# A change to a kernel

A Trainium2 kernel in raw Bass. Each change is traced through the code before it is run; then its result is given, and at the end why.

## The inputs

From the reference program:

~~~python
D_MODEL = 1024
BATCH = 1
SEQ = 512
DEPTH = 2
N_A = DEPTH // 2
N_B = DEPTH - N_A
N_VRES = max(N_A - 1, 0)
HEAD_DIM = 64
N_HEADS = D_MODEL // HEAD_DIM
D_FF = 4 * D_MODEL
DECAY_LORA = 64
AAA_LORA = 64
MV_LORA = 32
GATE_LORA = 160
Q_BLOCK = 128
N_MOD = 6
NORM_EPS = 1e-6
GN_EPS = 64e-5
L2_EPS = 1e-12
CTX_LEN = 256
GRID_W = 64
N_MIXERS = 2
EXPAND = 2
D_INNER = EXPAND * D_MODEL
MLSTM_HEADS = 4
MLSTM_HEAD_DIM = D_INNER // MLSTM_HEADS
CHUNK = 64
CONV_K = 3
FOURIER_GROUPS = 8
FOURIER_GROUP_DIM = D_INNER // FOURIER_GROUPS
N_MLSTM_LAYERS = (DEPTH + 1) // 2
N_FOURIER_LAYERS = DEPTH // 2
LAST_MLSTM = ((DEPTH - 1) // N_MIXERS) * N_MIXERS
EPS = 1e-6
H = MLSTM_HEADS
DH = MLSTM_HEAD_DIM
_drawn_inputs = setup_inputs
def setup_inputs(seed=0):
    out = dict(first_inputs(seed))
    for name, value in second_inputs(seed + 1).items():
        if name != "x":
            out[name + "_2"] = value
    return out
def setup_inputs(seed=0):
    import zlib
    import numpy as np
    out = dict(_drawn_inputs(seed))
    spreads = {}
    factors = {'rw_w1': 8.0,
     'rw_w2': 8.0,
     'rw_kk': 3.925,
     'rw_ka': 3.745,
     'rw_lnw': 4.175,
     'rw_lnb': 6.234,
     'kv_norm_g': 8.0,
     'kv_mod_b': 8.0,
     'kv_kg': 8.0,
     'fx_qg': 8.0,
     'm_conv_b_2': 2.97,
     'm_b_i_2': 8.0}
    for name, (base, spread) in spreads.items():
        noise = np.random.default_rng([zlib.crc32(name.encode()), seed]).standard_normal(out[name].shape)
        drawn = base * np.exp(spread * noise) if base else spread * noise
        out[name] = __import__('jax').numpy.asarray(drawn.astype(out[name].dtype))
    for name, factor in factors.items():
        out[name] = (out[name] * factor).astype(out[name].dtype)
    return out
~~~

## The kernel

This version passes the check below. Parts that the changes do not touch are left out, as marked.

~~~python
from contextlib import ExitStack
import numpy as np
import concourse.bass as bass
from concourse import mybir
F32 = mybir.dt.float32
F32R = mybir.dt.float32r
ACT = mybir.ActivationFunctionType
ALU = mybir.AluOpType
AX = mybir.AxisListType
ds = bass.ds
P = 128
T = 512
D = 1024
KT = D // P
# ... lines 15 to 19 left out
CH = 64
# ... lines 21 to 23 left out
RAW, SPL = 2, 2
NACC = 4
# ... lines 26 to 32 left out
def blocks(w, width=256, kt=8):
    w = np.asarray(w)
    rows, n = w.shape
# ... lines 36 to 44 left out
def stream(x):
    def mlp(i):
        up, down = x["mlp_up"][i], x["mlp_down"][i]
# ... lines 48 to 76 left out
    for h in range(4):
        c, after = slice(512 * h, 512 * (h + 1)), slice(512 * (h + 1), 512 * (h + 2))
        gate = np.zeros((1, P, 12, P), wif.dtype)
        for t in range(3):
            for d in range(2):
                part = wif[d, t, c].reshape(4, P, 8).transpose(1, 0, 2)
# ... lines 83 to 102 left out
def vectors(x):
# ... lines 104 to 116 left out
    v["kg"], v["qg"] = cols(np.tile(x["kv_kg"], 2)), cols(np.tile(x["fx_qg"][0], 2))
# ... lines 118 to 121 left out
    bias = np.zeros((P, 1), np.float32)
    for d in range(2):
        bias[64 * d:64 * d + 4, 0] = x["m_b_i_2"][0, d]
        bias[64 * d + 32:64 * d + 36, 0] = x["m_b_f_2"][0, d]
    v["bif"] = bias
# ... lines 127 to 129 left out
def constants():
    c = {}
    i = np.arange(P)
    same = i[:, None] // 64 == i[None] // 64
    c["ident"] = np.eye(P)
    c["ones"] = np.ones((P, P))
    c["head"] = same * 1.0
    t = np.arange(CH)
    c["mrec"] = np.concatenate([i[:, None] % CH < t[None], i[:, None] % CH <= t[None]], 1)
    c["eye"] = i[:, None] % CH == t[None]
# ... lines 140 to 145 stand in the diff
    c["zero"] = np.zeros((P, 1))
    c["epsg"] = np.full((P, 1), GN_EPS)
    return {k: np.asarray(v, np.float32) for k, v in c.items()}
def folded_channels():
    order = [np.concatenate([np.arange(P), [P], np.arange(2 * P - 1, P, -1)]) + 2 * P * g for g in range(ET // 2)]
    return np.concatenate(order)
def dft_tables():
    a = 2 * np.pi * (np.arange(256)[:, None] * np.arange(P + 1)[None] % 256) / 256
    sin = np.sin(a[:, :P])
    ch = np.concatenate([np.cos(a), sin], 1).reshape(2, P, HC).transpose(1, 0, 2)
    b = 2 * np.pi * (np.arange(T)[:, None] * np.arange(HC)[None] % T) / T
# ... lines 157 to 161 left out
def layout(x):
# ... lines 163 to 165 left out
    arrays = {
        "wst": np.concatenate([b for _, _, b in seq]),
        "vec": np.concatenate(list(vec.values()), 1),
        "con": np.concatenate(list(con.values()), 1),
# ... lines 170 to 180 left out
        at = 0
# ... lines 182 to 185 left out
class Dry:
# ... lines 187 to 189 left out
    tensor_copy = tensor_reduce = reciprocal = memset = dma_start = then_inc = wait_ge = nop = _same
    tensor_tensor_scan = affine_select = _same
class Engine:
    def __init__(self, book, name):
        self.book, self.name, self.latest = book, name, None
        self.made, self.took = {}, {}
    def up(self, sem):
        self.made[sem] = self.made.get(sem, 0) + 1
        self.latest = sem
        return sem, 1
# ... lines 200 to 207 left out
    def last(self):
        return self.latest, self.book.base.get(self.latest, 0) + self.made[self.latest]
    def need(self, sem, k=1):
        self.took[sem] = self.took.get(sem, 0) + k
        return sem, self.book.base.get(sem, 0) + self.took[sem]
    def again(self, sem):
        n = self.took.get(sem, 0)
        self.took[sem] = n + 1
        if isinstance(n, int) and n == 0:
            return []
        return [(sem, self.book.base.get(sem, 0) + n)]
    def loop(self, e, n, body):
# ... lines 220 to 223 left out
        def at(start, step, i):
            return {s: start.get(s, 0) + (i * step[s] if step[s] else 0) for s in step}
# ... lines 226 to 232 left out
        self.label, self.handle, self.base, self.made = label, handle, 0, 0
    def inc(self):
        self.made += 1
        return self.handle, 1
# ... lines 237 to 239 left out
    def at(self, n):
        return self.handle, self.base + n
class Book:
    def __init__(self, nc, ctx):
        self.nc, self.ctx, self.base, self.sems = nc, ctx, {}, {}
        self.spare, self.live, self.named = {}, [], []
        self.engines = [Engine(self, n) for n in ("pe", "act", "dve", "pool", "sp")]
    def sem(self, name):
        if name not in self.sems:
            self.sems[name] = self.ctx.enter_context(self.nc.semaphore(name))
        return self.sems[name]
    def flag(self, name):
        if name in self.spare or self.spare:
            s = self.spare.pop(name if name in self.spare else next(iter(self.spare)))
        else:
            again = sum(1 for n in self.named if n == name)
# ... lines 256 to 271 left out
def program(nc, A, out, plan, vat, cat):
    ctx = ExitStack()
    with ctx:
        book = Book(nc, ctx)
        PE, AC, VE, GP, SP = book.engines
        sem = book.sem
        signal = book.flag
        def fixed(name, shape, dt=F32):
            return ctx.enter_context(nc.sbuf_tensor(name, shape, dt))
# ... lines 281 to 299 left out
        def tiles(name, at, n=None, dt=F32, shape=None):
            shape = shape or [P, n, T]
            words = int(np.prod(shape[1:]))
            assert at * T + words <= NT * T, (name, at, words, NT)
            if name not in named:
                named[name] = nc.alloc_sbuf_tensor_at(name, shape, dt, offset=off0 + at * 2048)
            return named[name]
        ps = ctx.enter_context(nc.psum_tensor("ps", [P, 8, 512], F32))
        def V(name, i=None, n=1):
            at, width = vat[name]
            return vec[:, at:at + width] if i is None else vec[:, at + i:at + i + n]
        def C(name):
            at, width = cat[name]
            return con[:, at:at + width]
        ident, ones, head = C("ident"), C("ones"), C("head")
# ... lines 315 to 330 left out
        def settle(e):
            e.nop(nofuse=True)
# ... lines 333 to 395 left out
        acc_ready = sem("acc_ready")
        acc_free = [sem(f"acc_free{b}") for b in range(NACC)]
        turn = {"acc": 0, "banks": NACC}
# ... lines 399 to 485 left out
        def square(e, k, src, squared, summed, ring=None):
# ... lines 487 to 489 left out
        def square_sum(e, k, squared, summed, ring=None, to=7, n=4):
# ... lines 491 to 495 left out
        def root(e, rooted, at=7):
# ... lines 497 to 506 left out
        def norm_of_x(gain, shift, fresh=True):
# ... lines 508 to 557 left out
            def _(pool):
                for k, name in enumerate(LAGGED):
                    pool.memset(started[:, k:k + 1], 0.0).then_inc(*GP.up(sem(name)))
                pool.wait_ge(sem("con_loaded"), 16)
                split_weights(pool, SPL)
# ... lines 563 to 574 left out
            def _(pe):
                pe.wait_ge(sem("con_loaded"), 16)
                for k in range(KT):
                    square_sum(pe, k, squared, summed)
                spread_root(pe, inverted, spread)
# ... lines 580 to 609 left out
        with nc.Block() as block:
# ... lines 611 to 628 left out
            def _(sp):
                load_weights(sp, ahead(*rwkv_inputs)[0] - 1)
            @block.gpsimd
            def _(pool):
                split_weights(pool, ahead(*rwkv_inputs)[1] - 1)
# ... lines 634 to 673 left out
            def _(dve):
                def scale(k):
                    dve.scalar_tensor_tensor(x_sb[:, k], x_sb[:, k], coef[:, 0, k:k + 1], ps[:, 7], ALU.mult,
                                             ALU.mult).then_inc(*scaled.inc())
# ... lines 678 to 752 left out
                for n in range(2):
                    rr = slice(64 * n, 64 * n + 64)
# ... lines 755 to 772 left out
            def _(act):
# ... lines 774 to 777 left out
                def keep():
# ... lines 779 to 781 left out
                    act.activation(ps[:, 3 + parts_made[0] % 2], hpad[:, k, 1:], ACT.Copy,
                                   scale=stay[:, KT * j + k:KT * j + k + 1]).then_inc(*own_part.inc())
# ... lines 784 to 798 left out
                def hidden(x, func, hi, rows=slice(0, P)):
                    read_out(x, func, rows=rows)
                    act.wait_ge(*AC.last())
                    act.activation(hi, x, ACT.Copy).then_inc(*hid_high.inc())
                def hidden_half(n, func):
                    rr = slice(64 * n, 64 * n + 64)
                    hidden(hid[rr, 0], func, hidh[rr, 0], rr)
                def decays_of(g):
                    if g:
                        act.wait_ge(*keys_made.at(g))
                    act.activation(ps[:, 4], a_sb[:, g], ACT.Identity, bias=one_ka[:, g:g + 1],
                                   scale=V("pair", 5 * g + 1)).then_inc(*gain_made.inc())
# ... lines 811 to 815 left out
                    act.activation(ps[:, 7], r_sb[:, g], ACT.Copy).then_inc(*r_copied.inc())
                    c = cum[:, g % 2].rearrange("p (c t) -> p c t", t=CH)
                    act.activation(ep[:, g % 2, :, 1:], c, ACT.Exp, scale=-HALF).then_inc(*decays.inc())
                    act.activation(en[:, g % 2], cum[:, g % 2], ACT.Exp, scale=HALF).then_inc(*decays.inc())
# ... lines 820 to 827 left out
                for k in range(KT):
                    high(2)
                    read_out(r_sb[:, k], ACT.Copy)
# ... lines 831 to 833 left out
                hidden_half(1, ACT.Copy)
# ... lines 835 to 839 left out
                for k in range(KT):
                    high(1)
                    read_out(k_sb[:, k], ACT.Copy)
                    act.wait_ge(*AC.last())
                    if k >= 2:
                        act.wait_ge(*kk_summed.at(k - 1))
                    act.activation(ksq[:, k % 2], k_sb[:, k], ACT.Square, scale=kkw(k)).then_inc(*kk_squared.inc())
                for g in range(KT):
                    read_out(w_sb[:, g], ACT.Sigmoid, V("w0", g))
                    read_out(a_sb[:, g], ACT.Sigmoid, V("a0", g))
                    if g == 4:
                        act.wait_ge(*kk_summed.at(KT))
                        act.activation(kk_inv[:, 0], ps[:, 7, :64], ACT.Sqrt).then_inc(*kk_rooted.inc())
                decays_of(0)
                for g in range(KT):
# ... lines 855 to 861 stand in the diff
        tt = annex[:, 8:10].rearrange("p a (s t) -> p (a s) t", t=32)
        tn = annex[:, 10:12].rearrange("p a (s t) -> p (a s) t", t=32)
        tmp = annex[:, 12]
        t11 = [annex[:, 13:15].rearrange("p a t -> p (a t)"), arena[:, 69:71].rearrange("p a t -> p (a t)")]
        d_blk, d_inv, d_turn = (nc.dram_tensor(n, (2, P, 1024), F32, kind="Internal").ap()
# ... lines 867 to 913 left out
        before = {name: order[i - 7][0] for i, (name, _) in enumerate(order) if i >= 7}
        phase_start()
        with nc.Block() as block:
# ... lines 917 to 921 left out
            inverted, inv_out, inv_in = signal("blocks_inverted"), signal("inverse_out"), signal("inverse_in")
# ... lines 923 to 925 left out
            def rows(c2):
# ... lines 927 to 971 left out
            def _(pool):
# ... lines 973 to 975 left out
                for hf in HALVES:
                    pool.wait_ge(*blk_in.at(16 * (hf + 1)))
                    for s in range(1, 31):
                        n = 31 - s
                        part = tmp[:, :s * n].rearrange("p (i j) -> p i j", j=n)
                        row = tt[:, s:s + 1, s + 1:].broadcast_to([P, s, n])
# ... lines 982 to 989 left out
            def _(pe):
# ... lines 991 to 1001 left out
                def turned(unit, src):
                    begin(unit)
                    for c in range(4):
                        o = pe.transpose(ps[:, unit_bank[unit], P * c:P * c + P], src[:, P * c:P * c + P], ident)
                    end(o, unit)
# ... lines 1007 to 1016 left out
                def item(buf, i, n=CH):
                    return buf[:, n * i:n * i + n]
# ... lines 1019 to 1370 left out
        def linear(e, name, xhi, xlo, part=(0, None), nk=8, width=256, **kw):
# ... lines 1372 to 1382 left out
        def one_of(buf, i):
            return buf[:, ds(i, 1)].rearrange("p a t -> p (a t)")
        def add_to_x(e, gate, n=KT):
# ... lines 1386 to 1426 left out
            def _(sp):
                for n in range(8):
                    load_cond(sp, n)
                load_weights(sp, ahead(*names)[0])
            @block.gpsimd
            def _(pool):
                split_weights(pool, ahead(*names)[1])
            @block.tensor
            def _(pe):
                block_of(pe, firsts["g2"][1], 0, sgh, sgl, 2, D)
                pe.wait_ge(*PE.need(sem("x_ready"), KT))
                summed_blocks(pe, lambda j: block_of(pe, firsts["wo"][1] + j, 0, hh, hl, KT, 256), squared, summed)
# ... lines 1439 to 1445 left out
                    act.activation(hh[:, k], yg[:, k % 2], ACT.Copy).then_inc(*AC.up(sem("rounded")))
# ... lines 1447 to 1470 left out
                        dve.wait_ge(*VE.need(sem("rounded")))
# ... lines 1472 to 1506 left out
        def mlp_phase(layer, gain_no, context=False):
# ... lines 1508 to 1510 left out
            with nc.Block() as block:
# ... lines 1512 to 1543 left out
                def cond_ends(dve):
                    dve.wait_ge(*cond_used.at(NCOND))
                    chain = sem("dve")
# ... lines 1547 to 1577 left out
                def _(sp):
                    load_weights(sp, ahead(*names)[0])
                @block.gpsimd
                def _(pool):
                    split_weights(pool, ahead(*names)[1])
# ... lines 1583 to 1647 left out
                def _(dve):
                    def up_tile(n):
                        bank()
                        VE.skip(acc_ready, 1)
                        dve.wait_ge(*mid_high.at(n + 1))
                        dve.tensor_tensor(midl[n // KT % 2][:, n % KT], rsq[:, n % 4],
                                          midh[n // KT % 2][:, n % KT].bitcast(F32), ALU.subtract).then_inc(*mid_low.inc())
                    def down_tile(m):
                        b = bank()
                        dve.wait_ge(*VE.need(acc_ready))
                        dve.scalar_tensor_tensor(x_sb[:, m], ps[:, b], mod[layer][:, 40 + m:41 + m], x_sb[:, m], ALU.mult,
                                                 ALU.add).then_inc(*VE.up(acc_free[b]))
                    norm_dve(dve)
                    for at, (what, q) in enumerate(order):
                        if at == len(order) - 1:
                            if context:
                                dve.wait_ge(*c_rooted.at(1))
                                dve.reciprocal(cstat[:, 1], cstat[:, 0]).then_inc(*c_inverted.inc())
# ... lines 1666 to 1669 left out
                        if layer == 0 and at == 2:
                            gate = mod[0][:, 40:48]
                            dve.wait_ge(*cond_used.at(4))
                            dve.scalar_tensor_tensor(gate, gate, 1.0, V("modb0", 40, 8), ALU.add,
                                                     ALU.add).then_inc(*VE.up(sem("dve")))
                            dve.wait_ge(*VE.last())
# ... lines 1676 to 1679 left out
                                down_tile(k)
                            for n in range(NCOND):
                                if cond_slot[n] == KT * at + k:
                                    cond_block(dve, n)
        mlp_phase(0, 1)
        kk_sb, q_sb, g_sb = tiles("kk_sb", 32, KT), tiles("q_sb", 48, KT), tiles("g_sb", 56, KT)
# ... lines 1686 to 1692 stand in the diff
            norm_pe, norm_act, norm_dve, normed = norm_of_x(lambda k: coef[:, 4, k:k + 1], lambda k: kvm[:, k:k + 1])
            @block.sync
            def _(sp):
                load_weights(sp, ahead(*names)[0])
            @block.gpsimd
            def _(pool):
                split_weights(pool, ahead(*names)[1])
            @block.tensor
            def _(pe):
                norm_pe(pe)
                q0 = firsts["kvk"][1]
                block_by_tile(pe, q0, hh, hl, normed)
                block_of(pe, q0 + 1, 0, hh, hl, KT, 256)
                linear(pe, "kvk", hh, hl, part=(2, 4))
# ... lines 1707 to 1710 left out
            def _(act):
                norm_act(act)
                for k in range(KT):
                    b = bank()
                    act.wait_ge(*AC.need(acc_ready))
                    act.activation(kk_sb[:, k], ps[:, b], ACT.Copy).then_inc(*AC.up(acc_free[b]))
                b = bank()
                act.wait_ge(*AC.need(acc_ready))
                act.activation(f16[:, 0], ps[:16, b], ACT.Identity, bias=V("fb")[:16]).then_inc(*AC.up(acc_free[b]))
                act.wait_ge(*AC.last())
                act.activation(f16[:, 1], f16[:, 0], ACT.Abs).then_inc(*AC.up(sem("f_z")))
                act.wait_ge(*AC.last())
                act.activation(f16[:, 1], f16[:, 1], ACT.Exp, scale=-1.0).then_inc(*AC.up(sem("f_z")))
                act.wait_ge(*AC.last())
                act.activation(f16[:, 1], f16[:, 1], ACT.Ln, bias=1.0).then_inc(*AC.up(sem("f_z")))
            @block.vector
            def _(dve):
                norm_dve(dve)
                VE.skip(acc_ready, KT + 1)
                chain = sem("dve")
                dve.memset(f16[:, 3], 1.0).then_inc(*VE.up(chain))
                dve.wait_ge(*VE.need(sem("f_z"), 3))
                dve.tensor_scalar(f16[:, 2], f16[:, 0], 0.0, None, ALU.min).then_inc(*VE.up(chain))
                dve.wait_ge(*VE.last())
                dve.tensor_tensor(f16[:, 2], f16[:, 2], f16[:, 1], ALU.subtract).then_inc(*VE.up(chain))
                dve.wait_ge(*VE.last())
                dve.tensor_tensor_scan(f16[:, 0], f16[:, 3], f16[:, 2], 0.0, ALU.mult, ALU.add).then_inc(*VE.up(chain))
                dve.wait_ge(*VE.last())
                dve.tensor_scalar(fneg[:], f16[:, 0], -1.0, None, ALU.mult).then_inc(*VE.up(chain))
                turn["evac"] = KT + 1
                for j in range(4):
                    for t in range(4):
                        b = bank()
                        dve.wait_ge(*VE.need(acc_ready))
                        dve.tensor_copy(vtok[:, t, 256 * j:256 * j + 256],
                                        ps[:, b, :256]).then_inc(*VE.up(acc_free[b]))
        phase_start()
        with nc.Block() as block:
            norm_pe, norm_act, norm_dve, normed = norm_of_x(lambda k: coef[:, 2, k:k + 1], lambda k: mod[1][:, k:k + 1],
                                                            fresh=False)
            @block.vector
            def _(dve):
                norm_dve(dve)
            @block.sync
            def _(sp):
                load_weights(sp, ahead("fq")[0])
            @block.gpsimd
            def _(pool):
                split_weights(pool, ahead("fq")[1])
            @block.tensor
            def _(pe):
                q0 = firsts["fq"][1]
                block_by_tile(pe, q0, hh, hl, normed)
                block_of(pe, q0 + 1, 0, hh, hl, KT, 256)
                linear(pe, "fq", hh, hl, part=(2, 8))
            @block.scalar
            def _(act):
                norm_act(act)
                for to, func in ((q_sb, ACT.Copy), (g_sb, ACT.Sigmoid)):
                    def four(e, i):
                        for j in range(4):
                            b = bank()
                            e.wait_ge(*AC.need(acc_ready))
# ... lines 1774 to 1979 stand in the diff
            def _(sp):
                load_weights(sp, ahead("fo")[0])
            squared, summed = signal("x_squared"), signal("square_summed")
            @block.gpsimd
            def _(pool):
                split_weights(pool, ahead("fo")[1])
            @block.tensor
            def _(pe):
                summed_blocks(pe, lambda j: block_of(pe, firsts["fo"][1] + j, 0, oh, ol, KT, 256), squared, summed)
            @block.scalar
            def _(act):
                squares_of_x(act, squared, summed)
            @block.vector
            def _(dve):
                add_to_x_once(dve, lambda m: mod[1][:, 16 + m:17 + m])
        mlp_phase(1, 3, context=True)
        h2h, h2l = (tiles(n, a, dt=F32R, shape=[P, KT, TA]) for n, a in (("h2h", 8), ("h2l", 20)))
        LAT = slice(TX, TA)
        sq2 = tiles("sq2", 38, 4)
        d_keep = nc.dram_tensor("d_keep", (P, KT, T), F32, kind="Internal").ap()
        HM = 4
        xms = [tiles(f"xm{j}", at, shape=[P, 4, TA]) for j, at in enumerate((32, 0))]
# ... lines 2002 to 2005 left out
        rowt = fixed("rowt", [P, NACC])
# ... lines 2007 to 2019 left out
        with nc.Block() as block:
# ... lines 2021 to 2024 left out
            rooted, inverted, spread = signal("rooted"), signal("inverted"), signal("root_spread")
            x_final, x_kept = signal("x_final"), signal("x_kept")
            squared, summed = signal("x_squared"), signal("square_summed")
            rooted2, inverted2, spread2 = signal("rooted_again"), signal("inverted_again"), signal("root_spread_again")
            scaled, rounded, parted = signal("h_scaled"), signal("h_rounded"), signal("h_parted")
# ... lines 2030 to 2039 left out
            def _(sp):
                sp.wait_ge(*x_final.at(KT))
                sp.dma_start(d_keep, x_sb[:]).then_inc(*x_kept.dma())
                load_weights(sp, ahead(*names)[0])
            @block.gpsimd
            def _(pool):
                split_weights(pool, ahead(*names)[1])
# ... lines 2047 to 2100 left out
            def _(act):
# ... lines 2102 to 2108 left out
                def silu(h, m):
                    act.wait_ge(*AC.need(sem("conv_done")))
                    act.activation(xc[:, m % 2], xc[:, m % 2], ACT.Silu,
                                   bias=V("convb", 4 * h + m)).then_inc(*AC.up(sem("silu")))
# ... lines 2113 to 2115 left out
                def round_h(n):
                    src, gain, norm, shift, k, part, width = h_of(n)
# ... lines 2118 to 2237 left out
            def _(act):
                act.wait_ge(*AC.need(sem("gz_ready")))
                act.activation(gl[:], gz[:], ACT.Abs).then_inc(*AC.up(sem("gl")))
                act.wait_ge(*AC.last())
                act.activation(gl[:], gl[:], ACT.Exp, scale=-1.0).then_inc(*AC.up(sem("gl")))
                act.wait_ge(*AC.last())
                act.activation(gl[:], gl[:], ACT.Ln, bias=1.0).then_inc(*AC.up(sem("gl")))
            @block.vector
            def _(dve):
                def step(o, s=None):
                    o.then_inc(*VE.up(s or sem("dve")))
                    dve.wait_ge(*VE.last())
# ... lines 2250 to 2314 left out
                    pe.matmul(ps[:, 6 + n % 2], one, nrow[rr, n % 2], start=True, stop=True).then_inc(*PE.up(sem("spread")))
# ... lines 2316 to 2362 left out
                    act.wait_ge(*AC.need(sem("spread")))
# ... lines 2364 to 2420 left out
                def step(o, s=None):
                    o.then_inc(*VE.up(s or sem("dve")))
                    dve.wait_ge(*VE.last())
# ... lines 2424 to 2486 left out
        def gated(e, func, free=None):
# ... lines 2488 to 2508 left out
            def _(pool):
                split_weights(pool, ahead("o")[1])
            @block.tensor
            def _(pe):
                linear(pe, "o", h2h, h2l, tokens=((TX, T),))
            @block.scalar
            def _(act):
                AC.loop(act, 4, lambda e, i: gated(e, ACT.Sigmoid, lambda j: AC.again(sem(f"gt_used{j}"))))
# ... lines 2517 to 2533 left out
                def _(sp):
                    load_weights(sp, ahead(name)[0])
                @block.gpsimd
                def _(pool):
                    split_weights(pool, ahead(name)[1])
                @block.tensor
                def _(pe):
                    linear(pe, name, xhi, xlo, **kw)
# ... lines 2542 to 2567 left out
                def _(sp):
                    load_weights(sp, ahead(name)[0])
                @block.gpsimd
                def _(pool):
                    split_weights(pool, ahead(name)[1])
# ... lines 2573 to 2582 left out
                def _(act):
                    squares_of_x(act, squared, summed)
                @block.vector
                def _(dve):
                    add_to_x_once(dve, gate)
# ... lines 2588 to 2612 left out
            def _(pool):
                split_weights(pool, ahead("fu")[1])
# ... lines 2615 to 2735 left out
            def _(act):
                root(act, rooted)
            @block.tensor
            def _(pe):
                spread_root(pe, inverted, spread)
            @block.vector
            def _(dve):
                inverse_root(dve, rooted, inverted)
                dve.wait_ge(*spread.at(1))
                for k in range(KT):
                    dve.scalar_tensor_tensor(res[:, k], x_sb[:, k], V("normf", k), ps[:, 7], ALU.mult,
                                             ALU.mult).then_inc(*res_ready.inc())
            @block.sync
            def _(sp):
                for j in range(4):
                    sp.wait_ge(*res_ready.at(2 * j + 2))
                    sp.dma_start(out[:, 2 * j:2 * j + 2], res[:, 2 * j:2 * j + 2]).then_inc(*out_written.dma())
                sp.wait_ge(*out_written.at(64))
# ... lines 2754 to 2765 left out
~~~

## The check

Each version is built for the chip and then run in the instruction-level simulator with its race detector on. The run must end, and the outputs must be finite and agree with the reference within bounds. A version can fail by a data race, a semaphore race, a deadlock, NaN or inf, wrong values, a read of memory that it has not written, or a refusal by the build. The simulator fills memory that was never written with NaN and refuses most reads of bytes that still belong to an earlier tile.

## Change 1, to the kernel above

~~~diff
--- before.py
+++ after.py
@@ -140,6 +140,8 @@
     c["centre"] = np.eye(P) - same / 64
     c["keep"] = np.tile(np.arange(T) % CH != 0, (P, 1))
     c["causal"] = np.where(i[None] <= i[:, None], 0.0, -1e30)
+    c["pick"] = (i[:, None] < 48) & (i[:, None] // 16 != 1) & (i[:, None] % 16 == np.arange(16)[None])
+    c["slide"] = np.arange(30)[None] == 14 + i[:, None] // 64
     c["fwd"] = (i[:, None] <= i[None]) * 1.0
     c["rev"] = (i[:, None] >= i[None]) * 1.0
     c["epsn"] = np.full((P, 1), NORM_EPS)
@@ -855,7 +857,6 @@
                     if g + 1 < KT:
                         decays_of(g + 1)
                     read_out(v_sb[:, g], ACT.Copy)
-        pair_sel = fixed("pair_sel", [16, P])
         annex = nc.alloc_sbuf_tensor_at("annex", [P, 16, T], F32, offset=ring_at)
         tb = [arena[:, 16], annex[:, 15]]
         yinv, ysq = tiles("yinv", 73, shape=[P, 2, 64]), tiles("ysq", 17, 2)
@@ -1686,7 +1687,6 @@
         vtok = tiles("vtok", 40, shape=[P, 4, D])
         f16 = tiles("f16", 64, shape=[16, 4, T])
         fneg = tiles("fneg", 68, shape=[16, T])
-        ftok = fixed("ftok", [P, 4, 16])
         phase_start()
         with nc.Block() as block:
             names = ("kvk", "kvf", "kvv")
@@ -1774,206 +1774,241 @@
                             settle(e)
                             e.activation(one_of(to, 4 * i + j), ps[:, b], func).then_inc(*AC.up(acc_free[b]))
                     AC.loop(act, 2, four)
-        fall = tiles("fall", 8, 16)
-        qk_sq = tiles("qk_sq", 72, 2)
-        qk_rms = tiles("qk_rms", 30, shape=[P, 2, 64])
-        rows = tiles("rows", 26, shape=[16, 2, T])
+        lengths = tiles("lengths", 8, shape=[16, 2, T])
+        qk_sq = tiles("qk_sq", 70, 4)
+        rms_split, f_split = tiles("rms_split", 26, 2, F32R), tiles("f_split", 28, 1, F32R)
+        pair_rows = tiles("pair_rows", 29, shape=[P, KT, P], dt=F32R)
+        unit_r, pick_r = tiles("unit_r", 31, shape=[P, 2, P], dt=F32R), tiles("pick_r", 24, shape=[P, 16], dt=F32R)
+        qgs = fixed("qgs", [P, 1])
+        LOW = slice(32, 48)
         phase_start()
         with nc.Block() as block:
+            cleared, picked, f_high = signal("rows_cleared"), signal("pick_rounded"), signal("f_high")
+            squared, summed = [signal("q_squared"), signal("k_squared")], signal("qk_summed")
+            rooted, inverted, root_high = signal("qk_rooted"), signal("qk_inverted"), signal("root_high")
+            sides = (q_sb, kk_sb)
+            @block.gpsimd
+            def _(pool):
+                pool.memset(rms_split[:].bitcast(F32), 0.0).then_inc(*cleared.inc())
+                pool.memset(f_split[:].bitcast(F32), 0.0).then_inc(*cleared.inc())
             @block.tensor
             def _(pe):
-                for t in range(4):
-                    o = pe.transpose(ps[:, 7, 16 * t:16 * t + 16], f16[:, 0, P * t:P * t + P], ident[:16, :16])
-                o.then_inc(*PE.up(sem("f_turned")))
-                def two_heads(e, i):
-                    for j in range(2):
-                        e.wait_ge(*PE.need(sem("qk_squared")))
-                        for t in range(4):
-                            o = e.matmul(ps[:, 5 + j, ds(2 * i + 16 * t, 2)], qk_sq[:, j, P * t:P * t + P],
-                                         head[:, 0:P:64], start=True, stop=True)
-                        o.then_inc(*PE.up(sem("qk_sum")))
-                PE.loop(pe, KT, two_heads)
-                for h in range(16):
-                    for w in PE.again(acc_free[h % 4]):
-                        pe.wait_ge(*w)
-                    pe.matmul(ps[:, h % 4], ident[:16, h:h + 1].broadcast_to([16, P]), fneg[:], start=True,
-                              stop=True).then_inc(*PE.up(acc_ready))
-                pe.wait_ge(*PE.need(sem("qk_inverse")))
                 for j in range(2):
-                    for t in range(4):
-                        o = pe.transpose(ps[:16, 5 + j, P * t:P * t + P], qk_rms[:, j, 16 * t:16 * t + 16], ident)
-                    o.then_inc(*PE.up(sem("qk_rows")))
+                    for k in range(KT):
+                        pe.wait_ge(*squared[j].at(k + 1))
+                        o = pe.matmul(ps[:16, 5 + j], C("slide")[:, 14 - 2 * k:30 - 2 * k], qk_sq[:, 2 * j + k % 2],
+                                      start=k == 0, stop=k == KT - 1)
+                        o.then_inc(*summed.inc())
             @block.scalar
             def _(act):
-                def two_heads(e, i):
-                    for j, src in enumerate((q_sb, kk_sb)):
-                        e.wait_ge(sem("qk_sum"), book.base[sem("qk_sum")] + 2 * i + j - 1)
-                        settle(e)
-                        e.activation(qk_sq[:, j], one_of(src, i), ACT.Square).then_inc(*AC.up(sem("qk_squared")))
-                AC.loop(act, KT, two_heads)
-                act.wait_ge(sem("qk_sum"), book.base[sem("qk_sum")] + 2 * KT)
-                act.activation(qk_rms[:], ps[:, 5:7, :64], ACT.Sqrt, bias=C("epsn"),
-                               scale=1.0 / 64).then_inc(*AC.up(sem("qk_rms")))
-                for h in range(16):
-                    act.wait_ge(*AC.need(acc_ready))
-                    act.activation(fall[:, h], ps[:, h % 4], ACT.Copy).then_inc(*AC.up(acc_free[h % 4]))
-                act.wait_ge(*AC.need(sem("qk_rows"), 2))
-                act.activation(rows[:], ps[:16, 5:7], ACT.Copy).then_inc(*AC.up(sem("rows_ready")))
+                def root_of(j):
+                    act.wait_ge(*summed.at(KT * (j + 1)))
+                    act.activation(lengths[:, j], ps[:16, 5 + j], ACT.Sqrt, bias=C("epsn")[:16],
+                                   scale=1.0 / 64).then_inc(*rooted.inc())
+                def high_of(j):
+                    act.wait_ge(*inverted.at(j + 1))
+                    act.activation(rms_split[:16, j], lengths[:, j], ACT.Copy).then_inc(*root_high.inc())
+                for k in range(KT):
+                    if k >= 2:
+                        act.wait_ge(*summed.at(k - 1))
+                    act.activation(qk_sq[:, k % 2], q_sb[:, k], ACT.Square).then_inc(*squared[0].inc())
+                act.activation(pick_r[:], C("pick"), ACT.Copy).then_inc(*picked.inc())
+                act.activation(unit_r[:, 0], ident, ACT.Copy)
+                act.activation(unit_r[:, 1], C("causal"), ACT.Copy)
+                act.wait_ge(*cleared.at(2))
+                act.activation(f_split[:16, 0], fneg[:], ACT.Copy).then_inc(*f_high.inc())
+                root_of(0)
+                act.wait_ge(*picked.at(1))
+                for k in range(KT):
+                    row = pick_r[:, 2 * k:2 * k + 2].bitcast(F32).rearrange("p (h c) -> p h c", c=1)
+                    act.activation(pair_rows[:, k].rearrange("p (h c) -> p h c", h=2), row.broadcast_to([P, 2, 64]), ACT.Copy)
+                high_of(0)
+                root_of(1)
+                high_of(1)
             @block.vector
             def _(dve):
-                dve.wait_ge(*VE.need(sem("f_turned")))
-                dve.tensor_copy(ftok[:], ps[:, 7, :64].rearrange("p (t h) -> p t h", h=16)).then_inc(*VE.up(sem("dve")))
-                dve.wait_ge(*VE.need(sem("qk_rms")))
-                dve.reciprocal(qk_rms[:], qk_rms[:]).then_inc(*VE.up(sem("qk_inverse")))
-        qn, kn = tiles("qn", 24, shape=[P, T]), tiles("kn", 25, shape=[P, T])
-        vp = tiles("vp", 28, shape=[P, 4, P])
-        otile = tiles("otile", 29, shape=[P, T])
-        sc, pr = tiles("sc", 64, 4), tiles("pr", 68, 2)
-        ptr = tiles("ptr", 70, 4)
+                def low_of(j):
+                    dve.wait_ge(*root_high.at(j + 1))
+                    dve.tensor_tensor(rms_split[LOW, j], lengths[:, j], rms_split[:16, j].bitcast(F32), ALU.subtract)
+                def inverse_of(j):
+                    dve.wait_ge(*rooted.at(j + 1))
+                    dve.reciprocal(lengths[:, j], lengths[:, j]).then_inc(*inverted.inc())
+                dve.tensor_scalar(qgs[:], V("qg", 0), 0.125, None, ALU.mult)
+                for k in range(KT):
+                    if k >= 2:
+                        dve.wait_ge(*summed.at(KT + k - 1))
+                    dve.tensor_tensor(qk_sq[:, 2 + k % 2], kk_sb[:, k], kk_sb[:, k], ALU.mult).then_inc(*squared[1].inc())
+                    if k == 1:
+                        dve.wait_ge(*f_high.at(1))
+                        dve.tensor_tensor(f_split[LOW, 0], fneg[:], f_split[:16, 0].bitcast(F32), ALU.subtract)
+                    if k == 1:
+                        inverse_of(0)
+                        low_of(0)
+                inverse_of(1)
+                low_of(1)
+        otile = tiles("otile", 25, shape=[P, T])
+        pr, ptr = tiles("pr", 64, 4), [tiles(f"ptr{b}", 8 + 4 * b, 4) for b in range(2)]
         oh, ol = tiles("oh", 48, KT, F32R), tiles("ol", 32, KT, F32R)
-        sm = fixed("sm", [P, 4, 3])
-        qgs = fixed("qgs", [P, 1])
-        ftp = fixed("ftp", [P, 4, 2])
-        items = [(h, t) for h in range(2) for t in range(4)]
-        NI = len(items)
-        score_bank = [0, 1, 2, 0, 1, 2, 0, 1]
+        sums = fixed("sums", [P, 4, 2, 4])
+        top = fixed("top", [P, 4])
+        NI = 8 * KT
         phase_start()
-        scored, read, turned_read = sem("scores"), sem("scores_read"), sem("turned_read")
         with nc.Block() as block:
+            scaled, normed = signal("scale_spread"), signal("qk_normed")
+            scored, topped, raised = signal("scores"), signal("max_ready"), signal("exp_done")
+            turned, copied, totalled = signal("p_turned"), signal("p_copied"), signal("values_done")
+            inverse, spread = signal("sum_inverse"), signal("sum_spread")
+            gated, weighted, rounded, parted = signal("o_gated"), signal("o_weighted"), signal("o_rounded"), signal("o_parted")
+            def item(n):
+                return n // 8, n // 4 % 2, n % 4
             @block.tensor
             def _(pe):
-                def prepare(e):
-                    e.wait_ge(*PE.need(sem("pair_ready")))
-                    for j, b in enumerate((3, 7)):
-                        o = e.matmul(ps[:, b], pair_sel[:], rows[:, j], start=True, stop=True)
-                    o.then_inc(*PE.up(sem("scale_ready")))
-                    e.wait_ge(*PE.need(sem("qk_normed")))
-                def scores(e, i, n, free=None):
-                    h, t = items[n]
+                def scale(i):
+                    if i:
+                        pe.wait_ge(*normed.at(2 * i))
+                    if i >= 2:
+                        pe.wait_ge(*weighted.at(i - 1))
+                    for j in range(2):
+                        pe.matmul(ps[:, 6 + j], pair_rows[:48, i], rms_split[:48, j], start=True,
+                                  stop=True).then_inc(*scaled.inc())
+                def scores(n):
+                    i, h, t = item(n)
+                    if n % 8 == 0:
+                        pe.wait_ge(*normed.at(2 * i + 2))
+                    if n >= 3:
+                        pe.wait_ge(*raised.at(n - 2))
+                    rr, w = slice(64 * h, 64 * h + 64), P * (t + 1)
+                    pe.matmul(ps[:, n % 3, :w], q_sb[rr, i, P * t:P * t + P], kk_sb[rr, i, :w], start=True, stop=False)
+                    pe.matmul(ps[:, n % 3, :w], pick_r[:48, 2 * i + h:2 * i + h + 1].broadcast_to([48, P]), f_split[:48, 0, :w],
+                              start=False, stop=False)
+                    pe.matmul(ps[:, n % 3, P * t:w], unit_r[:, 0], unit_r[:, 1], start=False, stop=True).then_inc(*scored.inc())
+                def turn(n):
+                    t = n % 4
+                    pe.wait_ge(*raised.at(n + 1))
+                    if n >= 2:
+                        pe.wait_ge(*copied.at(n - 1))
+                    for k in range(t + 1):
+                        o = pe.transpose(ps[:, 3 + n % 2, P * k:P * k + P], pr[:, n % 4, P * k:P * k + P], ident)
+                    o.then_inc(*turned.inc())
+                def values(g):
+                    i, h = g // 2, g % 2
+                    pe.wait_ge(*copied.at(4 * g + 4))
+                    if h == 0 and i:
+                        pe.wait_ge(*gated.at(i))
                     rr = slice(64 * h, 64 * h + 64)
-                    if free is not None:
-                        e.wait_ge(read, book.base.get(read, 0) + NI * i + free + 1)
-                    e.matmul(ps[:, score_bank[n], :P * (t + 1)], qn[rr, P * t:P * t + P], kn[rr, :P * (t + 1)],
-                             start=True, stop=True).then_inc(*PE.up(scored))
-                def turned(e, i, n):
-                    h, t = items[n]
-                    e.wait_ge(*PE.need(sem("p_ready")))
-                    if n >= 2:
-                        e.wait_ge(turned_read, book.base.get(turned_read, 0) + NI * i + n - 1)
-                    for s in range(t + 1):
-                        o = e.transpose(ps[:, 4 + n % 2, P * s:P * s + P], pr[:, n % 2, P * s:P * s + P], ident)
-                    o.then_inc(*PE.up(sem("p_turned")))
-                def values(e, i, h):
-                    rr = slice(64 * h, 64 * h + 64)
-                    if h == 0:
-                        e.wait_ge(*PE.need(sem("v_copied")))
-                        e.wait_ge(sem("o_gated"), book.base.get(sem("o_gated"), 0) + 2 * i)
-                    e.wait_ge(turned_read, book.base.get(turned_read, 0) + NI * i + 4 * h + 4)
-                    for s in range(4):
-                        o = e.matmul(ps[rr, 6, P * s:], vp[:, s, rr], ptr[:, s, P * s:], start=s == 0, stop=s == 3)
-                    o.then_inc(*PE.up(sem("o_done")))
-                def turn_of(e, i, more=True):
-                    scores(e, i, 2)
-                    for n in range(NI):
-                        if n + 3 < NI:
-                            scores(e, i, n + 3, n)
-                        elif more and n == 5:
-                            prepare(e)
-                        elif more:
-                            scores(e, i, n - 6, n)
-                        if n == 4:
-                            values(e, i, 0)
-                        turned(e, i, n)
-                    values(e, i, 1)
-                prepare(pe)
-                scores(pe, 0, 0)
-                scores(pe, 0, 1)
-                PE.loop(pe, KT - 1, turn_of)
-                turn_of(pe, KT - 1, more=False)
+                    for k in range(4):
+                        o = pe.matmul(ps[rr, 5, P * k:], vtok[:, k, 64 * g:64 * g + 64], ptr[g % 2][:, k, P * k:], start=k == 0,
+                                      stop=k == 3)
+                    o.then_inc(*totalled.inc())
+                def spread_sums(i):
+                    pe.wait_ge(*inverse.at(i + 1))
+                    if i + 1 < KT:
+                        pe.wait_ge(*normed.at(2 * i + 4))
+                    for t in range(4):
+                        for h in range(2):
+                            o = pe.matmul(ps[64 * h:64 * h + 64, 6, P * t:P * t + P],
+                                          sums[:, i % 2 + 2, h, t:t + 1].broadcast_to([P, 64]), ident, start=True, stop=True)
+                    o.then_inc(*spread.inc())
+                scale(0)
+                scores(0)
+                scores(1)
+                for n in range(NI):
+                    if n + 2 < NI:
+                        scores(n + 2)
+                    turn(n)
+                    if n % 4 == 1 and n > 4:
+                        values(n // 4 - 1)
+                    if n % 8 == 0 and n:
+                        spread_sums(n // 8 - 1)
+                    if n % 8 == 4 and n + 4 < NI:
+                        scale(n // 8 + 1)
+                values(2 * KT - 1)
+                spread_sums(KT - 1)
             @block.scalar
             def _(act):
-                def select(e, i):
-                    for h in range(2):
-                        src = ident[:16, ds(2 * i + h, 1)] if not isinstance(i, int) else ident[:16, 2 * i + h:2 * i + h + 1]
-                        o = e.activation(pair_sel[:, 64 * h:64 * h + 64], src.broadcast_to([16, 64]), ACT.Copy)
-                    o.then_inc(*AC.up(sem("pair_ready")))
-                def exp(e, n):
-                    h, t = items[n]
+                def exp(n):
+                    i, h, t = item(n)
                     w = P * (t + 1)
-                    e.wait_ge(*AC.need(sem("max_ready")))
-                    e.activation(pr[:, n % 2, :w], sc[:, n % 4, :w], ACT.Exp, bias=sm[:, n % 4, 0:1],
-                                 accum_out=sm[:, n % 4, 1:2]).then_inc(*AC.up(sem("exp_done")))
-                def turn_of(e, i, more=True):
-                    for n, (h, t) in enumerate(items):
-                        if n + 1 < NI:
-                            exp(e, n + 1)
-                        elif more:
-                            exp(e, 0)
-                        e.wait_ge(*AC.need(sem("p_turned")))
-                        e.activation(ptr[:, 0:t + 1, P * t:P * t + P], ps[:, 4 + n % 2, :P * (t + 1)].rearrange(
-                            "p (s t) -> p s t", t=P), ACT.Copy).then_inc(*AC.up(turned_read))
-                        if n == 0:
-                            e.activation(vp[:], vtok[:, :, ds(i * P, P)], ACT.Copy).then_inc(*AC.up(sem("v_copied")))
-                        if n == 1 and more:
-                            select(e, i + 1)
-                select(act, 0)
-                exp(act, 0)
-                AC.loop(act, KT - 1, turn_of)
-                turn_of(act, KT - 1, more=False)
+                    act.wait_ge(*topped.at(n + 1))
+                    if n >= 4:
+                        act.wait_ge(*turned.at(n - 3))
+                    if n % 8 == 0 and i >= 2:
+                        act.wait_ge(*inverse.at(i - 1))
+                    act.activation(pr[:, n % 4, :w], ps[:, n % 3, :w], ACT.Exp, bias=top[:, n % 4:n % 4 + 1],
+                                   accum_out=sums[:, i % 2, h, t:t + 1]).then_inc(*raised.inc())
+                def copy(n):
+                    t, g = n % 4, n // 4
+                    act.wait_ge(*turned.at(n + 1))
+                    if t == 0 and g >= 2:
+                        act.wait_ge(*totalled.at(g - 1))
+                    act.activation(ptr[g % 2][:, 0:t + 1, P * t:P * t + P],
+                                   ps[:, 3 + n % 2, :P * (t + 1)].rearrange("p (s t) -> p s t", t=P),
+                                   ACT.Copy).then_inc(*copied.inc())
+                def round_of(i):
+                    act.wait_ge(*weighted.at(i + 1))
+                    act.activation(oh[:, i], otile[:], ACT.Copy).then_inc(*rounded.inc())
+                exp(0)
+                exp(1)
+                for n in range(NI):
+                    copy(n)
+                    if n + 2 < NI:
+                        exp(n + 2)
+                    if n % 8 == 4 and n > 8:
+                        round_of(n // 8 - 1)
+                round_of(KT - 1)
             @block.vector
             def _(dve):
-                chain = sem("dve")
-                dve.tensor_scalar(qgs[:], V("qg", 0), 0.125, None, ALU.mult).then_inc(*VE.up(chain))
-                dve.wait_ge(*VE.last())
-                def step(e, o, s=chain):
-                    o.then_inc(*VE.up(s))
-                    e.wait_ge(*VE.last())
-                def prepare(e, i):
-                    e.tensor_copy(ftp[:], ftok[:, :, ds(2 * i, 2)]).then_inc(*VE.up(chain))
-                    e.wait_ge(*VE.need(sem("scale_ready")))
-                    e.scalar_tensor_tensor(qn[:], one_of(q_sb, i), qgs[:, 0:1], ps[:, 3], ALU.mult,
-                                           ALU.mult).then_inc(*VE.up(chain))
-                    step(e, e.scalar_tensor_tensor(kn[:], one_of(kk_sb, i), V("kg", 0), ps[:, 7], ALU.mult,
-                                                   ALU.mult), sem("qk_normed"))
-                def softmax(e, i, n):
-                    h, t = items[n]
-                    k, w = n % 4, P * (t + 1)
-                    e.wait_ge(*VE.need(scored))
-                    step(e, e.scalar_tensor_tensor(sc[:, k, :w], ps[:, score_bank[n], :w], ftp[:, t, h:h + 1],
-                                                   one_of(fall, 2 * i + h)[:, :w], ALU.add, ALU.add), read)
-                    step(e, e.tensor_tensor(sc[:, k, P * t:w], sc[:, k, P * t:w], C("causal"), ALU.add))
-                    e.tensor_reduce(sm[:, k, 0:1], sc[:, k, :w], AX.X, ALU.max,
-                                    negate=True).then_inc(*VE.up(sem("max_ready")))
-                def divide(e, n):
-                    h, t = items[n]
-                    k, w = n % 4, P * (t + 1)
-                    e.wait_ge(*VE.need(sem("exp_done")))
-                    step(e, e.reciprocal(sm[:, k, 2:3], sm[:, k, 1:2]))
-                    e.tensor_scalar(pr[:, n % 2, :w], pr[:, n % 2, :w], sm[:, k, 2:3], None,
-                                    ALU.mult).then_inc(*VE.up(sem("p_ready")))
-                def gate(e, i, h):
-                    rr = slice(64 * h, 64 * h + 64)
-                    e.wait_ge(*VE.need(sem("o_done")))
-                    step(e, e.tensor_tensor(otile[rr], ps[rr, 6], one_of(g_sb, i)[rr], ALU.mult), sem("o_gated"))
-                def turn_of(e, i, more=True):
-                    for n in range(NI):
-                        divide(e, n)
-                        if n + 2 < NI:
-                            softmax(e, i, n + 2)
-                        elif more:
-                            softmax(e, i + 1, n - 6)
-                        if n == 5 and more:
-                            prepare(e, i + 1)
-                        if n == 5:
-                            gate(e, i, 0)
-                    gate(e, i, 1)
-                    step(e, e.tensor_copy(one_of(oh, i), otile[:]))
-                    step(e, e.tensor_tensor(one_of(ol, i), otile[:], one_of(oh, i).bitcast(F32), ALU.subtract))
-                prepare(dve, 0)
-                softmax(dve, 0, 0)
-                softmax(dve, 0, 1)
-                VE.loop(dve, KT - 1, turn_of)
-                turn_of(dve, KT - 1, more=False)
+                def norm(i, j):
+                    x, gain = ((q_sb, qgs[:, 0:1]), (kk_sb, V("kg", 0)))[j]
+                    dve.wait_ge(*scaled.at(2 * i + j + 1))
+                    dve.scalar_tensor_tensor(x[:, i], x[:, i], gain, ps[:, 6 + j], ALU.mult, ALU.mult).then_inc(*normed.inc())
+                def maximum(n):
+                    w = P * (n % 4 + 1)
+                    dve.wait_ge(*scored.at(n + 1))
+                    if n >= 4:
+                        dve.wait_ge(*raised.at(n - 3))
+                    dve.tensor_reduce(top[:, n % 4:n % 4 + 1], ps[:, n % 3, :w], AX.X, ALU.max, negate=True).then_inc(*topped.inc())
+                def inverse_of(i):
+                    dve.wait_ge(*raised.at(8 * i + 8))
+                    if i >= 2:
+                        dve.wait_ge(*spread.at(i - 1))
+                    dve.reciprocal(sums[:, i % 2 + 2], sums[:, i % 2]).then_inc(*inverse.inc())
+                def gate(i):
+                    dve.wait_ge(*totalled.at(2 * i + 2))
+                    if i:
+                        dve.wait_ge(*parted.at(i))
+                    dve.tensor_tensor(otile[:], ps[:, 5], g_sb[:, i], ALU.mult).then_inc(*gated.inc())
+                def weigh(i):
+                    dve.wait_ge(*spread.at(i + 1))
+                    dve.wait_ge(*gated.at(i + 1))
+                    dve.tensor_tensor(otile[:], otile[:], ps[:, 6], ALU.mult).then_inc(*weighted.inc())
+                def part(i):
+                    dve.wait_ge(*rounded.at(i + 1))
+                    dve.tensor_tensor(ol[:, i], otile[:], oh[:, i].bitcast(F32), ALU.subtract).then_inc(*parted.inc())
+                norm(0, 0)
+                norm(0, 1)
+                maximum(0)
+                maximum(1)
+                for n in range(NI):
+                    if n + 2 < NI:
+                        maximum(n + 2)
+                    i, at = n // 8, n % 8
+                    if at == 0 and i:
+                        inverse_of(i - 1)
+                    elif at == 2 and i:
+                        gate(i - 1)
+                    elif at == 3 and i:
+                        weigh(i - 1)
+                    elif at == 6 and i:
+                        part(i - 1)
+                    if at == 4 and i + 1 < KT:
+                        norm(i + 1, 0)
+                    elif at == 5 and i + 1 < KT:
+                        norm(i + 1, 1)
+                inverse_of(KT - 1)
+                gate(KT - 1)
+                weigh(KT - 1)
+                part(KT - 1)
         phase_start()
         with nc.Block() as block:
             @block.sync
~~~

### Trace

1. Hunks in order.
   - Constants: adds `pick` (16 columns) and `slide` (30 columns).
   - Removes fixed `pair_sel` and `ftok`.
   - Tiles: `lengths` 8-9, `qk_sq` 70-73, `rms_split` 26-27, `f_split` 28, `pair_rows` 29-30, `unit_r` 31, `pick_r` 24, and fixed `qgs`.
   - First block: PSUM banks 5 and 6; flags `cleared`, `picked`, `f_high`, `squared`, `summed`, `rooted`, `inverted`, `root_high`.
   - Second block: `otile` 25, `pr` 64-67, `ptr` 8-15, `oh` 48-55, `ol` 32-39, `sums`, `top`; banks 0-2 scores, 3-4 transposes, 5 values, 6-7 scales with 6 also for the spread sums; fourteen flags.

2. Shapes of the constants. `slide[:, 14-2k:30-2k]` runs from 14:30 (k=0) to 0:16 (k=7), and its one stands at column 2k + p//64, so the squares of heads 2k and 2k+1 land on rows 2k and 2k+1. `pick` is one on rows 0-15 and 32-47 where row%16 equals the column. Rows 16-31 are zero on both operands, because the memsets clear them. A 48-row contraction therefore adds high and low.

3. Space. `con` grows by 46 words, 184 bytes. Removing `pair_sel` (512), `ftok` (256), `sm` (48) and `ftp` (32) outweighs the added `sums` (128) and `top` (16). The tile top, 74, matches the old `yinv` at 73. Unit 31 has no printed earlier owner; lines that might use it are left out. `kk_sb` starts at 32, and `unit_r` takes 256 of unit 31's 512 words.

4. Does the first block stall? ACT squares q with `summed.at(k - 1)`, so matmul k-2 has freed the slot. DVE squares k=0 and 1 into slots 2 and 3, then waits `f_high.at(1)`, which ACT raises after its eight squares; these need only the j=0 matmuls. `inverse_of(0)` waits `rooted.at(1)`, which needs `summed` 8, again j=0 only. DVE then waits `summed.at(9)`, and PE j=1, k=0 already has `squared[1]` at 1. `root_of(1)` waits for 16. Every wait has an earlier source.

5. Memory order there. Pool clears, then ACT waits `cleared.at(2)` before writing the high rows. DVE writes rows 32-47 only after `f_high` or `root_high`, so the clear precedes it through ACT. `low_of` has both inputs starting at partition 0; only its output starts at 32, so no VectorE input pair spans quadrants. `lengths` is inverted, then read by ACT after `inverted`, then by DVE after `root_high`, which closes the same-engine read as well. `pick_r` is read back on ACT after `picked.at(1)`.

6. Several writes have no increment: `unit_r`, `pair_rows`, the low rows and `qgs`. Are they complete for the next block? The old code let PE read `rows` in the next block with nobody waiting on `rows_ready`, and `fneg` in a later one, each behind a block boundary. Its code is not printed; whether it also covers operations without an increment is the question left here. A boundary that drains the engines covers both.

7. Second block, score banks. `scores(n)` for n≥3 waits `raised.at(n - 2)`, so exp(n-3) has read bank n%3, and that exp waited for the maximum. n=3 waits 1; n=63 waits 61. The group is an fp32 matmul with `start=True` over w columns, the key decay over w, then the mask over the last 128. The matmul with the stop flag writes only those columns, but the Trainium skill's PSUM page states `last_mm` has no observable effect on hardware. The query decay is dropped; it is constant along a softmax row, and the new maximum is taken from the same scores. `unit_r[:, 0].T @ unit_r[:, 1]` gives the mask with queries on rows.

8. For h=1 the first matmul uses rows 64-127 and the next rows 0-47, in one bank. Can these collide? The Trainium skill's PSUM page warns that two TensorE writes from different row tiles of one tiling mode into one bank × quadrant collide. It also states matmuls complete in program order. Whether 48 rows at partition 0 form the same mode as 64 rows at 64 is not stated, nor whether the simulator models this. This is a real chip risk and the one unresolved access.

9. Transposes and `ptr`. `turn(n)` waits `copied.at(n - 1)`, so bank 3+n%2 is free. `exp(n)` for n≥4 waits `turned.at(n - 3)`, freeing the `pr` slot. `copy(8)` waits `totalled.at(1)`, i.e. values(0), which PE issues at n=5; copy(12) waits for values(1), issued at n=9. Values read `ptr[:, k, P*k:]`, exactly the blocks that t≥k wrote.

10. Bank 5. values(2), at n=13, waits `gated.at(1)`, and DVE runs gate(0) at n=10, after `totalled.at(2)`. Values(2i+1) writes the other 64 rows. Gate(0) needs values(1), issued at n=9, before scores(12). The order has no loop.

11. Bank 6 carries both scale and spread. scale(1) at n=4 waits `normed.at(2)`. spread_sums(0) at n=8 waits `inverse.at(1)` and `normed.at(4)`. scale(2) at n=12 waits `weighted.at(1)`, done by DVE at n=11. In general scale(i+1) precedes spread_sums(i) and protects weigh(i-1).

12. The last trip lacks that guard: spread_sums(7) has no scale(8) before it and no explicit `weighted` wait. Can it overwrite bank 6 while weigh(6) reads? part(6) at n=62 waits `rounded.at(7)`, and ACT issued that round only after `weighted.at(7)`. DVE then runs inverse_of(7), whose `inverse.at(8)` PE awaits. Norm(7) ended before scores(56). So weigh(6) is finished through semaphores.

13. Statistics. `top` slot n%4 waits `raised.at(n - 3)`. exp(16) waits `inverse.at(1)` before rewriting `sums[:, 0]`; inverse_of(2) waits `spread.at(1)` before rewriting `sums[:, 2]`. Inverse counts are 1 to 8, spread 1 to 8.

14. Deadlock, middle trip. ACT's round_of(0) at n=12 needs weigh(0), on DVE at n=11, after maximum(13). That needs scores(13), which needs exp(10), issued by ACT at n=8. DVE's part(0) at n=14 comes after maximum(16); scores(16) needs exp(13), issued by ACT at n=11, and `normed.at(6)` from n=13, which needs scale(2). All point backwards. At the tail scale(7) is at n=52 and n=60 is excluded by `n + 4 < NI`; DVE excludes norm(8) too.

15. Overlays. `oh[:, i]` covers `q_sb[:, i]` and is written after `weighted`, which follows all scores of pair i; `ol` covers `kk_sb[:, i]` likewise. Norm(i+1) touches other slices. `otile` is rewritten by gate(i) after `parted.at(i)`. Inside `_`, `def turn` is local and leaves the outer `turn` dictionary alone.

16. Operands. F32R inputs of the matmuls are written through F32R views; only the zero memsets use `.bitcast(F32)`, and zero needs no rounding. A dtype check on that writer is not visible here. GpSimd touches SBUF only, and VectorE reads at most one PSUM tensor.

17. Weighing: no counted wait fails and no value differs. The riskiest new access, spread_sums(7) on bank 6, is closed by `dve.wait_ge(*rounded.at(i + 1))` ahead of the last inverse. What remains is the row-tile question and the memset dtype, neither shown to be refused. The forecast is a pass.

Verdict before the run: it passes the check (chance of passing: 77 in 100).

### Result

The version failed with a data race.

~~~text
PsumBankConflict: PSUM bank conflict (core 0): PE WRITE(ps) and the earlier PE WRITE(ps) both use PSUM bank 1, partitions 0-31, and nothing orders them: the earlier instruction is PE instruction #5566 and engine PE is only synchronized with PE instructions through #5556. PSUM collision: two Tensor Engine matmuls from different row tiles (stationary operands at SBUF partitions 64 and 0, tiling mode 64x128) write the same PSUM bank quadrant (partitions 0-127 and 0-127) without ordering. The PE array runs different row tiles of one tiling mode concurrently; on trn2 this is NRT error 1004 (PSUM_COLLISION) at 4 or more fp32 columns per matmul and silently wrong sums at 1-2 columns.
Prior Instruction I-8896 :  PE Matmult wait:S[first_in5]>=44 out=[dt.float32@ps_set+512:[[4096, 128], [1, 128]]] in=[dt.float32@kk_sb_7407_set+262144:[[4096, 64], [1, 128]], dt.float32@q_sb_7408_set+262144:[[4096, 64], [1, 128]]] start_tensor_calc=True stop_tensor_calc=False tile_size=(64, 128) tile_position=(64, 0) 
Current Instruction I-8897 :  PE Matmult out=[dt.float32@ps_set+512:[[4096, 128], [1, 128]]] in=[dt.float32r@f_split_8742_set:[[512, 48], [1, 128]], dt.float32r@pick_r_8745_set+1:[[16, 48], [0, 128]]] start_tensor_calc=False stop_tensor_calc=False tile_size=(64, 128) tile_position=(0, 0) 
~~~

## Trying a fix

Step 8 found it: the message's bank 1 fits `scores(4)`, whose `q_sb`/`kk_sb` matmul sits at position (64, 0) and whose `pick_r`/`f_split` matmul sits at (0, 0), both in mode 64x128. A 128-row decay matmul removes the second row tile and keeps the sum.

~~~diff
--- before.py
+++ after.py
@@ -1880,5 +1880,5 @@
                     rr, w = slice(64 * h, 64 * h + 64), P * (t + 1)
                     pe.matmul(ps[:, n % 3, :w], q_sb[rr, i, P * t:P * t + P], kk_sb[rr, i, :w], start=True, stop=False)
-                    pe.matmul(ps[:, n % 3, :w], pick_r[:48, 2 * i + h:2 * i + h + 1].broadcast_to([48, P]), f_split[:48, 0, :w],
+                    pe.matmul(ps[:, n % 3, :w], pick_r[:, 2 * i + h:2 * i + h + 1].broadcast_to([P, P]), f_split[:, 0, :w],
                               start=False, stop=False)
                     pe.matmul(ps[:, n % 3, P * t:w], unit_r[:, 0], unit_r[:, 1], start=False, stop=True).then_inc(*scored.inc())
~~~

With 128 rows the decay matmul takes the whole array height, as the mask matmul does, so no second 64-row tile writes the bank. Rows 48-127 are zero in both operands: `pick` is false there, and the memset clears all of `f_split`. No count or space changes. The remaining risks are whether the change of tiling mode orders the writes, which the message's wording suggests, and faults after `scores(4)`; a pass is likelier. Chance of passing: 83 in 100.

The patched version passed the check.

The run confirms that the full-height decay matmul removes the conflict and that no later fault stops the kernel in this check; the patched version was not run on a chip. The patch cures the fault: the two 64-row tiles no longer meet within one item's score group, and no wait is added. It gives up no part of the change. The 48-row matmuls in `scale` all start at partition 0 and need no mending.

## Why change 1 failed

The message itself decides the case: row tiles of one tiling mode run concurrently, so two different ones may not write one bank and quadrant without ordering. Step 8 cites the same rule. A full-height matmul is no second row tile of that mode.

Before the change, each score bank took a single matmul per item. The decays and the mask were added afterwards by VectorE, and a wait on `read` came before a bank was reused.

The failing form can fail on a chip too, since every score matmul writes at least 128 columns, above the message's threshold for the error.

The trace in hindsight. Step 8 named the pair and the rule, then left it open: "Whether 48 rows at partition 0 form the same mode as 64 rows at 64 is not stated". Step 17 discounted it as "neither shown to be refused".

The assumption was that 48 rows might escape the mode. The Trainium skill's TensorE page describes an array built in strips of 32 rows. Forty-eight rows need two strips, the height of `rr`.

Step 8 also set in-order completion against the hazard. That does not separate the writes: the same page shows row-tiled matmuls starting about 4 ns apart and overlapping.

Step 17's "no counted wait fails" says nothing about this pair, which has no wait to count. Its "riskiest new access" was the wrong one: that was the score bank of step 8, and not bank 6. Step 16's dtype doubt did not stop the patched version, which keeps the same memsets. Step 2 credits the memsets with the zeros of both operands, but they clear only `rms_split` and `f_split`; the zeros of `pick_r` and `pair_rows` come from the constant `pick`.

To carry over. When matmuls with fewer than 128 contraction rows write one PSUM bank and quadrant, round each height up to its row tile and compare start partitions; two different row tiles of one mode need an ordering between them, and issue order does not supply it.
